# A change to a kernel

A Trainium2 kernel in raw Bass. Each change is traced through the code before it is run; then its result is given, and at the end why.

## The inputs

From the reference program:

~~~python
D_MODEL = 1024
BATCH = 1
SEQ = 512
DEPTH = 1
HEAD_DIM = 64
NSA_HEADS = 8
NSA_KV_GROUPS = 2
NSA_GROUP_SIZE = NSA_HEADS // NSA_KV_GROUPS
CMP_BLOCK = 32
CMP_STRIDE = 16
CMP_HIDDEN = 128
SEL_BLOCK = 64
SEL_TOP_N = 16
WINDOW = 512
Q_BLOCK = 128
FORCE_BONUS = 1.0e4
ROPE_THETA = 500000.0
ROPE_DIM = HEAD_DIM // 4
SGU_GROUPS = 4
SGU_CHUNK = 128
SGU_WIDTH = 512
SGU_GROUP_DIM = SGU_WIDTH // SGU_GROUPS
FFN_HIDDEN = -(-(8 * D_MODEL) // (3 * 256)) * 256
Q_WIDTH = NSA_HEADS * HEAD_DIM
KV_WIDTH = NSA_KV_GROUPS * HEAD_DIM
NSA_GATE_WIDTH = 3 * NSA_HEADS
MERGE_GATE_WIDTH = 2 * D_MODEL
IN_PROJ_WIDTH = Q_WIDTH + 6 * KV_WIDTH + NSA_GATE_WIDTH + 2 * SGU_WIDTH + MERGE_GATE_WIDTH
DEEPNORM_ALPHA = (2.0 * DEPTH) ** 0.25
DEEPNORM_BETA = (8.0 * DEPTH) ** -0.25
LN_EPS = 1e-5
NEG_INF = -1e30
kernel_name = "nsa_gmlp_hybrid_deepnorm"
~~~

The reference program's inputs, by name, type and shape:

~~~text
x: float32 [1, 512, 1024]
positions: int32 [1, 512]
w_in: float32 [1, 1024, 4376]
pe_ck: float32 [1, 32, 64]
w_ck1: float32 [1, 2048, 128]
w_ck2: float32 [1, 128, 64]
pe_cv: float32 [1, 32, 64]
w_cv1: float32 [1, 2048, 128]
w_cv2: float32 [1, 128, 64]
ln_sgu_g: float32 [1, 512]
ln_sgu_b: float32 [1, 512]
w_spatial: float32 [1, 4, 128, 128]
b_spatial: float32 [1, 4, 128]
w_branch_nsa: float32 [1, 512, 1024]
w_branch_sgu: float32 [1, 512, 1024]
w_out: float32 [1, 1024, 1024]
ln1_g: float32 [1, 1024]
ln1_b: float32 [1, 1024]
w_ffn_gate: float32 [1, 1024, 2816]
w_ffn_up: float32 [1, 1024, 2816]
w_ffn_down: float32 [1, 2816, 1024]
ln2_g: float32 [1, 1024]
ln2_b: float32 [1, 1024]
~~~

## The kernel

This version passes the check below. Parts that the changes do not touch are left out, as marked.

~~~python
def build_layer(nc, T):
    import math
    from contextlib import ExitStack
    import numpy as np
    import concourse.bass as bass
    from concourse import mybir
    fp32 = mybir.dt.float32
    f32r = mybir.dt.float32r
    i32 = mybir.dt.int32
    ALU = mybir.AluOpType
    ACT = mybir.ActivationFunctionType
    AX = mybir.AxisListType
    ds = bass.ds
    P = 128
    SEQ, D = T["x"].shape[1:]
    MT = SEQ // P
    KD = D // P
    DH = 64
    G, R = 2, 4
# ... lines 20 to 40 left out
    N_MERGE = 2 * D // 256
    U_BRANCH = U_FILL0 + N_MERGE - 2
    U_OUT = U_BRANCH + 4
    U_FFN = U_OUT + 4
    U_DOWN = U_FFN + FT
    U_SEVEN = U_FFN + 4
# ... lines 47 to 71 left out
    with ExitStack() as ctx:
        def sb(name, shape, dt, scope=ctx):
            return scope.enter_context(nc.sbuf_tensor(name, shape, dt))
        def sem(name):
            return ctx.enter_context(nc.semaphore(name))
        stage0 = sb("stage0", [P, 2048], fp32)
        lent = ExitStack()
        stage1 = sb("stage1", [P, 2048], fp32, lent)
        lent.close()
        vs = sb("vs", [P, 2048], f32r)
        stage = (stage0, stage1)
# ... lines 83 to 111 left out
        any_block = sb("any_block", [P, MT], fp32, first)
        pos_i = sb("pos_i", [P, MT], i32, first)
        pos_f = sb("pos_f", [P, MT], fp32, first)
        freq = sb("freq", [P, HALF], fp32, first)
        ang = sb("ang", [P, 2, MT, HALF], fp32, first)
        trig = sb("trig", [P, 2, MT, HALF], fp32, first)
        gates = sb("gates", [P, MT, G, R, 3], fp32, first)
        positional = ExitStack()
        pe_in = sb("pe_in", [16, 2, P], fp32, positional)
        positional.close()
        pch = sb("pch", [P, P], f32r, first)
        pcl = sb("pcl", [P, P], f32r, first)
        pe_t = sb("pe_t", [P, 2, 16], fp32, first)
        w2 = sb("w2", [P, 3, DH], fp32, first)
        w2h = sb("w2h", [P, 3, DH], f32r, first)
        w2l = sb("w2l", [P, 3, DH], f32r, first)
        hidh = sb("hidh", [P, G * NB], f32r, first)
        hidl = sb("hidl", [P, G * NB], f32r, first)
        hvh = sb("hvh", [P, G, PAIRS, NB], f32r, first)
        hvl = sb("hvl", [P, G, PAIRS, NB], f32r, first)
        nmax = sb("nmax", [P, 2, G], fp32, first)
        rsum = sb("rsum", [P, 2, G], fp32, first)
        rinv = sb("rinv", [P, 2, G], fp32, first)
        vstat = sb("vstat", [P, MT, 6], fp32, first)
        vmv = sb("vmv", [P, MT, 2], fp32, first)
        vrs = sb("vrs", [P, 4, MT], fp32, first)
        first.close()
        second = ExitStack()
        hid_sg = sb("hid_sg", [P, 2, SEQ], fp32, second)
        y = sb("y", [P, MT, D], fp32, second)
        lng = sb("lng", [P, 2, D], fp32, second)
        lnb = sb("lnb", [P, 2, D], fp32, second)
        stat = sb("stat", [P, MT, 2, 6], fp32, second)
# ... lines 145 to 150 stand in the diff
        second_h = sb("second_h", [P, 2048], f32r, early)
        second_l = sb("second_l", [P, 2048], f32r, early)
        first_h = sb("first_h", [P, 2048], f32r, early)
        first_l = sb("first_l", [P, 2048], f32r, early)
        early.close()
        fact = sb("fact", [P, FT, SEQ], fp32, second)
        second.close()
        raw = arena[:, :].rearrange("p (c m n) -> p c m n", c=5, m=MT)
        q_raw, kva, v_raw, u_raw = raw[:, 0], raw[:, 1], raw[:, 2], raw[:, 4]
        kvb = arena[:, 6144:6144 + MT * N_KVB].rearrange("p (m n) -> p m n", m=MT)
        kvb_end = 6144 + MT * N_KVB
        hid = arena[0:G * NB, kvb_end:kvb_end + 256].rearrange("p (c h) -> p c h", c=2)
        cmax = arena[:, kvb_end + 256:kvb_end + 288]
        csum_f = arena[:, kvb_end + 288:kvb_end + 320]
        csum = csum_f.rearrange("p (g m k) -> p g m k", g=G, m=MT)
        mask = arena[:, 7680:8192]
        x_sb = arena[:, 4096:8192].rearrange("p (m c) -> p m c", m=MT)
        merge = arena[:, 0:16 * SEQ].rearrange("p (f t) -> p f t", f=16)
        pc_flat = pcmp[:, :, :, :, :].rearrange("p a b c d -> p (a b c d)")
        turns, tmp_b = [pc_flat[:, P + 64 * i:P + 64 * i + 64].rearrange("p (a m j) -> p a m j", a=2, m=MT)
                        for i in range(2)]
        rope_t = pc_flat.rearrange("p (t m h j) -> p t m h j", t=4, m=MT, h=8)
        tok2 = pc_flat.rearrange("p (c g t) -> p c g t", c=2, g=G)
        flat = prob[:, :, :, :].rearrange("p a b c -> p a (b c)").rearrange(
            "p c (j g n) -> p c j g n", j=16, g=G)
        sct = pc_flat.rearrange("p (g t) -> p g t", g=G)
        kz = [t[:, 0:G * PAIRS * P].rearrange("p (g k n) -> p g k n", g=G, k=PAIRS) for t in (pth, ptl)]
        kz_diag = [[t[:, 512 * g:512 * g + PAIRS * (P + NB)].rearrange("p (k n) -> p k n", k=PAIRS)[:, :, 0:NB]
                    for g in range(G)] for t in (pth, ptl)]
        flath = oth[:, :, :].rearrange("p a b -> p (a b)").rearrange("p (c e) -> p c e", c=2)
        flatl = otl[:, :, :].rearrange("p a b -> p (a b)").rearrange("p (c e) -> p c e", c=2)
        def att(t, off, n):
            return t[:, off:off + n]
# ... lines 184 to 194 left out
        hth = ath[:, :].rearrange("p (k s) -> p k s", k=KD)
        htl = atl[:, :].rearrange("p (k s) -> p k s", k=KD)
        late_h, late_l = ath[:, 0:2048], atl[:, 0:2048]
        def raw_quads(b, ks, f):
            return stage[b][:, :].rearrange("p (k n) -> p k n", k=8)[:, ks, P * f:P * f + P]
# ... lines 200 to 213 left out
        ps = ctx.enter_context(nc.psum_tensor("ps", [P, 8, 512], fp32))
        PT0, O0, M0 = 2, 4, 6
        def ring(t, slot):
            return t[slot][:, :] if t is stage else t[:, slot, :]
# ... lines 218 to 226 left out
        def arrived(u):
            if u < U_FILL0:
                return u % 2, 32 * (u // 2)
            if u <= U_BRANCH:
                return 0, 32 * (U_FILL0 // 2 - 1) + 32 * (u - U_FILL0 + 1)
            return u % 2, 32 * (u // 2) + LATE[u % 2]
        def late_count(u, slot):
            return 16 * (u - slot) + LATE[slot]
        w_arrived = [sem("w_arrived0"), sem("w_arrived1")]
        w_hi, w_lo, w_used = sem("w_hi"), sem("w_lo"), sem("w_used")
# ... lines 237 to 249 left out
        op_hi, op_lo = sem("op_hi"), sem("op_lo")
        pe_tr, pe_ok = sem("pe_tr"), sem("pe_ok")
        flat_ok = sem("flat_ok")
        w2_hi, w2_lo = sem("w2_hi"), sem("w2_lo")
        hid_ok, hid_tr, hid_hi, hid_lo = sem("hid_ok"), sem("hid_tr"), sem("hid_hi"), sem("hid_lo")
        kz_zero, sct_done = sem("kz_zero"), sem("sct_done")
        sct_out = [sem("sct_out0"), sem("sct_out1")]
        cmp_done, cmp_hi, cmp_lo = sem("cmp_done"), sem("cmp_hi"), sem("cmp_lo")
        sc_done, sc_max, sc_exp, pcmp_ok = sem("sc_done"), sem("sc_max"), sem("sc_exp"), sem("pcmp_ok")
        gates_ok = sem("gates_ok")
        gelu_ok, vsq_in, vsq_ok, vln_ok = sem("gelu_ok"), sem("vsq_in"), sem("vsq_ok"), sem("vln_ok")
        vh_ok, vl_ok = sem("vh_ok"), sem("vl_ok")
        wt_done, wt_hi, wt_lo = sem("wt_done"), sem("wt_hi"), sem("wt_lo")
        mix_done, sgu_ok = sem("mix_done"), sem("sgu_ok")
        merge_half = sem("merge_half")
        merge_out = sem("merge_out")
        s_done, s_max, s_exp, rinv_ok = sem("s_done"), sem("s_max"), sem("s_exp"), sem("rinv_ok")
        p_ok = [sem("p_ok0"), sem("p_ok1")]
        pt_done, pt_hi, pt_lo = sem("pt_done"), sem("pt_hi"), sem("pt_lo")
        pv_done, o_hi, o_lo = sem("pv_done"), sem("o_hi"), sem("o_lo")
        o_top, o_end, vz_zero, vs_ok = sem("o_top"), sem("o_end"), sem("vz_zero"), sem("vs_ok")
        st_done, st_hi, st_lo = sem("st_done"), sem("st_hi"), sem("st_lo")
        sig_ok = sem("sig_ok")
        br_done, br_prod = sem("br_done"), sem("br_prod")
        mg_ok, mg_hi, mg_lo = sem("mg_ok"), sem("mg_hi"), sem("mg_lo")
        x2_arrived, ln_arrived = sem("x2_arrived"), sem("ln_arrived")
        var_ok, sq_ok = sem("var_ok"), sem("sq_ok")
        h_ok = [sem("h_ok0"), sem("h_ok1")]
        ht_done, ht_hi, ht_lo = sem("ht_done"), sem("ht_hi"), sem("ht_lo")
        ffn_half, silu_ok, fact_ok = sem("ffn_half"), sem("silu_ok"), sem("fact_ok")
        t_raw, t_hi, t_lo = sem("t_raw"), sem("t_hi"), sem("t_lo")
        mix_s1, mix_s2, mix_s3, mix_s4 = [sem(f"mix_s{k}") for k in range(1, 5)]
        quad_hi, quad_lo = sem("quad_hi"), sem("quad_lo")
# ... lines 283 to 288 stand in the diff
        STEPS = [(qt, g, pr, br) for qt in TILE_ORDER for g in range(G) for pr in range(2) for br in range(3)]
        N_STEPS = len(STEPS)
        SOFT_STEPS = [a for a in range(N_STEPS) if STEPS[a][3] < 2]
        SOFT = {a: s for s, a in enumerate(SOFT_STEPS)}
        PT_BANKS = [1 - pr if br == 2 else (qt + 2) // 2 for qt, g, pr, br in STEPS]
        PT_BEFORE = [sum(PT_BANKS[:a]) for a in range(N_STEPS + 1)]
        N_FILL = N_MERGE - 2
        PIECES = N_FILL * 2 * KD
        share = [FILL_SHARE[STEPS[i][0] if i < N_STEPS else -1] * FILL_BRANCH[i % 3] for i in range(N_STEPS + 3)]
        FILL_AT = [FILL_FIRST + round((PIECES - FILL_FIRST) * sum(share[:i]) / sum(share)) for i in range(N_STEPS + 4)]
        def fills_done(i):
            return FILL_AT[i] // KD
        QUARTERS = [[] for _ in range(N_STEPS + 3)]
        for v in range(N_FILL - 1):
            end = next(i for i in range(N_STEPS + 3) if fills_done(i + 1) >= 2 * v + 2)
            for quarter in range(4):
                at = end - end % 3 + 2 + 3 * (quarter // 2)
                QUARTERS[min(at, N_STEPS + 2)].append((U_FILL0 + v + 2, quarter))
        class Steps:
            def __init__(self, eng, s):
                self.eng, self.s, self.n = eng, s, 0
            def later(self, ins):
                ins.then_inc(self.s, 1)
                self.n = self.n + 1
            def __call__(self, ins):
                self.later(ins)
                self.eng.wait_ge(self.s, self.n)
        @block.sync
        def _(sp):
            def load(u, slot, parts, lo=None):
                sp.wait_ge(w_lo, u - 1 if lo is None else lo)
                for dst, src in parts:
                    sp.dma_start(dst, src).then_inc(w_arrived[slot], 16)
            def rows4(d, slot, kh, col, n):
                s = w4(stage, slot, n)
                return [(s[:, 2 * i:2 * i + 2, :], d[:, 4 * kh + 2 * i:4 * kh + 2 * i + 2, ds(col, n)])
                        for i in range(2)]
            def rows8(d, slot, col):
                s = w8(stage, slot)
                return [(s[:, 4 * i:4 * i + 4, :], d[:, 4 * i:4 * i + 4, ds(col, 256)]) for i in range(2)]
            for k in range(KD):
                sp.dma_start(x_sb[:, :, P * k:P * k + P], x_d[:, :, P * k:P * k + P]).then_inc(x_arrived[k], 16)
                sp.dma_start(w4(stage, k // 4)[:, k % 4, :], w_in_d[:, k, C_Q:C_Q + 512]).then_inc(q_arrived[k], 16)
# ... lines 332 to 347 left out
            def rows16(d, slot):
                s = w16(stage, slot)
# ... lines 350 to 357 left out
            def nsa_rows(col):
                s = w4(stage, 0)
                return [(s[DH * g:DH * g + DH, :, :], nsa_d[g][:, :, ds(col, 512)]) for g in range(G)]
            load(U_BRANCH, 0, nsa_rows(0), U_BRANCH)
            sp.wait_ge(pv_done, N_STEPS)
            load(U_BRANCH + 1, 1, rows4(sgu_d, 1, 0, 0, 512))
            load(U_BRANCH + 2, 0, nsa_rows(512))
            load(U_BRANCH + 3, 1, rows4(sgu_d, 1, 0, 512, 512))
# ... lines 366 to 374 left out
            with sp.Fori(0, FT // 2) as i:
                load(2 * i + U_FFN, 0, rows8(gate_d, 0, 256 * i))
                load(2 * i + U_FFN + 1, 1, rows8(up_d, 1, 256 * i))
            def down(j, slot):
                s = w2d(stage, slot)
# ... lines 380 to 396 left out
        def _(pool):
# ... lines 398 to 414 left out
            for i in range(2):
                for m in range(MT):
                    step(pool.tensor_scalar(ang[:, i, m, :], freq[:, :], pos_f[:, m:m + 1], None, ALU.mult))
                step(pool.tensor_scalar(turns[:, i], ang[:, i], 1.0 / (2 * math.pi), 0.25 * i, ALU.mult, ALU.add))
            step(pool.tensor_scalar(turns[:, :], turns[:, :], MAGIC, None, ALU.add))
            step(pool.tensor_scalar(turns[:, :], turns[:, :], -MAGIC, None, ALU.add))
            for part in (PI_1, PI_2, PI_3):
                step(pool.tensor_scalar(tmp_b[:, :], turns[:, :], -part, None, ALU.mult))
                step(pool.tensor_tensor(ang[:, :], ang[:, :], tmp_b[:, :], ALU.add))
            step(pool.tensor_scalar(ang[:, 1], ang[:, 1], math.pi / 2, None, ALU.add))
# ... lines 425 to 446 left out
            for col in (0, 2 * P):
# ... lines 448 to 450 left out
                step(pool.tensor_tensor(k[..., HALF:2 * HALF], t[2], t[3], ALU.add))
# ... lines 452 to 454 left out
            step(pool.tensor_tensor(q_heads[..., HALF:2 * HALF], t[2], t[3], ALU.add))
# ... lines 456 to 460 left out
            pool.tensor_tensor(k[..., HALF:2 * HALF], t[2], t[3], ALU.add).then_inc(roped, 1)
            pool.wait_ge(pe_ok, 1)
            for c, tok in ((0, tok_k), (1, tok_v)):
                step(pool.memset(flat[:, c, :, :, NCB:NB], 0.0))
                pool.wait_ge(tok, 4)
                for g in range(G):
                    src = tok2[:, c, g, :].rearrange("p (n j) -> p j n", j=8)
                    for jh in range(2):
                        step(pool.tensor_tensor(
                            flat[:, c, 8 * jh:8 * jh + 8, g, 0:NCB], src[:, :, jh:jh + NCB],
                            pe_t[:, c, 8 * jh:8 * jh + 8].rearrange("p (j n) -> p j n", n=1).broadcast_to([P, 8, NCB]),
                            ALU.add))
                src = flat[:, c].rearrange("p j g n -> p (j g n)")
                step(pool.tensor_copy(flath[:, c, :], src))
                pool.tensor_tensor(flatl[:, c, :], src, flath[:, c, :].bitcast(fp32),
                                   ALU.subtract).then_inc(flat_ok, 1)
            pool.wait_ge(vln_ok, MT)
            pool.memset(vz[:, :, :, :, :].rearrange("p a b c d -> p (a b c d)").bitcast(fp32), 0.0).then_inc(vz_zero, 1)
            pool.wait_ge(w_lo, U_MERGE1 + 1)
            for br, v in ((0, kva[:, :, 3 * P:4 * P]), (1, kvb[:, :, P:2 * P])):
                for g in range(G):
                    src = v[:, :, DH * g:DH * g + DH]
                    hi = v_t[:, br, :, g, g, :]
                    step(pool.tensor_copy(hi, src))
                    pool.tensor_tensor(v_t[:, br, :, g, 1 - g, :], src, hi.bitcast(fp32),
                                       ALU.subtract).then_inc(vs_ok, 1)
            for i in range(N_STEPS + 3):
                if i - 1 in SOFT:
                    a = SOFT[i - 1]
                    n = P * (STEPS[i - 1][0] + 1)
                    pool.wait_ge(rinv_ok, a + 1)
                    pool.tensor_scalar(prob[:, a % 2, 1, 0:n], prob[:, a % 2, 1, 0:n], rinv[:, a % 2, 1:2], None,
                                       ALU.mult).then_inc(p_ok[1], 1)
                if i % 12 == 2 and 14 <= i < N_STEPS:
                    n = i // 12
                    qt = TILE_ORDER[n - 1]
                    pool.wait_ge(o_top, PAIRS * n)
                    pool.tensor_tensor(otl[:, :, P * qt:P * qt + P], otop[:, :, :], obot[:, :, :],
                                       ALU.add).then_inc(o_lo, 1)
            def mix_first(n, b, again=True):
                pool.wait_ge(w_arrived[b], late_count(n + U_SEVEN, b))
                if again:
                    pool.wait_ge(quad_lo, 3 * n - 1)
                pool.tensor_tensor(quads(mix, 0), raw_quads(b, K0, 1), raw_quads(b, K1, 1),
                                   ALU.add).then_inc(mix_s1, 1)
            def mix_third(n, b):
# ... lines 507 to 512 stand in the diff
            mix_first(1, 1)
            mix_third(1, 1)
            with pool.Fori(1, N_SEVEN // 2) as j:
                for b in range(2):
                    mix_first(2 * j + b, b)
                    mix_third(2 * j + b, b)
        @block.scalar
        def _(act):
            def split(u, slot, n=2048):
                came, count = arrived(u)
                act.wait_ge(w_arrived[came], count)
                act.wait_ge(w_used, u - 1)
                act.copy(wh[:, slot, 0:n], stage[came][:, 0:n]).then_inc(w_hi, 1)
            def late_split(u, slot):
                act.wait_ge(w_arrived[slot], 16 * (u - slot) + LATE[slot])
                act.wait_ge(w_used, u - 1)
                act.copy(wh[:, slot, :], stage[slot][:, :]).then_inc(w_hi, 1)
            def hi(dst, src):
                return act.copy(dst, src)
            for k in range(KD):
                act.wait_ge(xt_done, k + 1)
                hi(xh[:, k, :], ps[:, 4 + k % 4, :]).then_inc(xt_hi, 1)
                act.wait_ge(q_arrived[k], 16)
                hi(w4(wh, k // 4)[:, k % 4, :], w4(stage, k // 4)[:, k % 4, :]).then_inc(
                    quarter_hi if k % 4 < 3 else w_hi, 1)
            def take_rows(c, dst, n, m):
                act.wait_ge(rows_done, 3 * c + m + 1)
                act.copy(dst[:, m, :], ps[:, m, 0:n]).then_inc(raw_act, 1)
            def chunk(u, c, dst, n, n_next=2048, both=True):
                split(u + 2, 0, n_next)
                for m in (0, 2):
                    take_rows(c, dst, n, m)
# ... lines 545 to 566 left out
            def operand_hi(t):
                act.wait_ge(tr_done, t + 1)
                bank = ps[:, 4 + t % 4, :]
                if t < 4:
                    for shifted in range(2):
                        for g in range(G):
                            of, to = rows_of(g), rows_of(g ^ shifted)
                            hi(k_t(ath, t - 2, g)[to, :], bank[of, :]).then_inc(op_hi, 1)
                else:
                    for h in range(2):
                        r = rows_of(h)
                        act.mul(q_t((t - 4) // 2)[r, 2 * (t % 2) + h, :], bank[r, :], -SCALE).then_inc(op_hi, 1)
# ... lines 579 to 585 left out
            hi(w2h[:, :, :], w2[:, :, :]).then_inc(w2_hi, 1)
# ... lines 587 to 593 left out
            def take_merge(f, u, second):
                if second:
# ... lines 596 to 606 left out
            def hidden_hi(c):
                act.wait_ge(hid_tr, c + 1)
                src = ps[:, 2 + c, 256:256 + G * NB]
                if c == 0:
                    hi(hidh[:, :], src).then_inc(hid_hi, 1)
                else:
                    hi(hvh[:, :, :, :], each_head(src)).then_inc(hid_hi, 1)
# ... lines 614 to 618 left out
            hi(wth[:, :, :].rearrange("p g t -> p (g t)"), ps[:, 5, :]).then_inc(wt_hi, 1)
# ... lines 620 to 622 left out
            for g in range(G):
                act.mul(kz_diag[0][g], ps[:, 2, NB * g:NB * g + NB].rearrange("p (k n) -> p k n", k=1).broadcast_to(
# ... lines 625 to 630 left out
            hi(oth[:, :, :], v_raw).then_inc(vh_ok, 1)
# ... lines 632 to 637 left out
            for j in range(PAIRS):
                for g in range(G):
                    r = slice(NB * j, NB * j + NB)
                    hi(vz[r, g, j, g, :], ps[r, 3, DH * g:DH * g + DH]).then_inc(cmp_hi, 1)
# ... lines 642 to 646 left out
            def take_o(w):
# ... lines 648 to 654 left out
                hi(oth[r, 2 * pr:2 * pr + 2, P * qt:P * qt + P],
# ... lines 656 to 658 left out
            for i in range(N_STEPS + 3):
                if 2 <= i < N_STEPS + 2:
# ... lines 661 to 664 left out
                    for b in range(PT_BANKS[a]):
                        act.wait_ge(pt_done, PT_BEFORE[a] + b + 1)
                        w = min(512, n - 512 * b)
                        if STEPS[a][3] == 2:
                            hi(pch[:, :], ps[:, PT0, 0:P]).then_inc(pt_hi, 1)
                        else:
                            hi(pth[:, 512 * b:512 * b + w], ps[:, PT0 + b, 0:w]).then_inc(pt_hi, 1)
# ... lines 672 to 685 left out
                for u, quarter in QUARTERS[i]:
                    if quarter == 0:
                        act.wait_ge(w_arrived[0], arrived(u)[1])
                        act.wait_ge(w_used, u - 1)
                    part = slice(512 * quarter, 512 * quarter + 512)
                    last = act.copy(wh[:, u % 2, part], stage[0][:, part])
                    last.then_inc(quarter_hi if quarter < 3 else w_hi, 1)
            for k in range(4):
                act.wait_ge(st_done, k + 1)
                hi(sgh[:, k, :], ps[:, 4 + k, :]).then_inc(st_hi, 1)
            act.wait_ge(merge_out, 16)
            for f in (0, 8, 4, 12):
                if f == 8:
                    late_split(U_BRANCH + 1, 1)
                act.activation(merge[:, f:f + 4, :], merge[:, f:f + 4, :], ACT.Sigmoid).then_inc(sig_ok, 1)
            with act.Fori(0, 2) as c:
                late_split(2 * c + U_BRANCH + 2, 0)
                for f in range(4):
                    act.wait_ge(mg_ok, 4 * c + f + 1)
                    act.copy(xh[:, ds(4 * c + f, 1), :], merge[:, ds(4 * c + f, 1), :]).then_inc(mg_hi, 1)
                late_split(2 * c + U_BRANCH + 3, 1)
            def split_to(dst, u, slot, used):
                act.wait_ge(w_arrived[slot], arrived(u)[1])
                act.wait_ge(w_used, used)
                act.copy(dst, stage[slot][:, :]).then_inc(w_hi, 1)
            late_split(U_OUT + 2, 0)
            late_split(U_OUT + 3, 1)
            split_to(first_h[:, :], U_FFN, 0, U_BRANCH)
            def root(k):
                m = k % MT
                act.wait_ge(var_ok, k + 1)
                act.activation(nrm[:, m, 1:2], nrm[:, m, 0:1], ACT.Sqrt).then_inc(sq_ok, 1)
            def ht_hi_of(m):
                act.wait_ge(ht_done, m + 1)
# ... lines 720 to 726 stand in the diff
            root(2)
            split_to(wh[:, 0, :], U_FFN + 2, 0, U_OUT + 3)
            ht_hi_of(2)
            root(3)
            ht_hi_of(3)
            split_to(wh[:, 1, :], U_FFN + 3, 1, U_FFN)
            def t_hi_of(k, q):
                act.wait_ge(t_raw, k + 1)
                hi(t_quad(xh, q), t_raw_quad(q)).then_inc(t_hi, 1)
            def silu_rows(i):
                u = 2 * i + U_FFN
                for f in range(2):
                    if f == 0:
                        act.wait_ge(ffn_half, 2 * i + 1)
                    else:
# ... lines 742 to 749 stand in the diff
            silu_rows(1)
            def mix_hi(n, pair):
                act.wait_ge((mix_s2, mix_s4)[pair], n + 1)
                if pair:
                    act.wait_ge(mix_s3, n + 1)
                hi(quads(wh, 2 + 2 * pair, 2), quads(mix, 2 * pair, 2)).then_inc(quad_hi, 1)
            def raw_hi(n, b):
                act.wait_ge(w_arrived[b], late_count(n + U_SEVEN, b))
                hi(quads(wh, 0, 2), raw_quads(b, K01, 0)).then_inc(quad_hi, 1)
            def last_hi(n, b):
                act.wait_ge(w_used, n + U_SEVEN)
                hi(quads(wh, 6), raw_quads(b, K1, 1)).then_inc(w_hi, 1)
            def prod_out(n):
                act.wait_ge(prod_done, 5 * n + 1)
                act.copy(part_sum[:, 0, :], ps[:, 0, 0:256]).then_inc(prod_copy, 1)
            def silu_sums(n, f):
                act.wait_ge(sum_ok, 2 * n + f + 1)
                act.activation(hid_sg[:, f, :], hid_sg[:, f, :], ACT.Silu).then_inc(silu_ok, 1)
            def seven(n, b, begin=False, end=False):
                if not begin:
                    act.wait_ge(prod_read, 4 * n - 2)
                prod_out(n)
                if not end:
                    act.wait_ge(prod_done, 5 * n + 2)
                    raw_hi(n + 1, 1 - b)
                if not end:
                    act.wait_ge(prod_done, 5 * n + 3)
                    mix_hi(n + 1, 0)
                if b == 0:
                    silu_sums(n, 0)
                if not end:
                    act.wait_ge(prod_done, 5 * n + 5)
                    mix_hi(n + 1, 1)
# ... lines 783 to 791 left out
            hi(spare_quad(wh), fact[:, 0, :]).then_inc(tile0_hi, 1)
# ... lines 793 to 801 left out
            act.wait_ge(w_arrived[0], late_count(U_DOWN, 0))
# ... lines 803 to 805 left out
            hi(wh[:, 0, 0:1024], stage[0][:, 0:1024]).then_inc(quad_hi, 1)
            act.wait_ge(prod_done, 5 * n + 3)
            hi(wh[:, 0, 1024:2048], stage[0][:, 1024:2048]).then_inc(w_hi, 1)
            hi(ah[:, 0, 1, :], fact[:, 1, :]).then_inc(a_hi, 1)
# ... lines 810 to 819 left out
            split_to(late_h, U_DOWN + N_DOWN - 2, 1, U_DOWN)
            tiles_hi(N_DOWN - 2, 2)
            tiles_hi(N_DOWN - 1, 3)
            split_to(wh[:, 1, :], U_DOWN + N_DOWN - 1, 0, U_DOWN + N_DOWN - 3)
# ... lines 824 to 826 left out
        def _(dve):
            step = Steps(dve, dve_step)
            def split(u, slot, n=2048):
                dve.wait_ge(w_hi, u + 1)
                dve.tensor_tensor(wl[:, slot, 0:n], stage[slot][:, 0:n], wh[:, slot, 0:n].bitcast(fp32),
                                  ALU.subtract).then_inc(w_lo, 1)
            def fill_split(u):
                dve.wait_ge(w_hi, u + 1)
                dve.tensor_tensor(wl[:, u % 2, :], stage[0][:, :], wh[:, u % 2, :].bitcast(fp32),
                                  ALU.subtract).then_inc(w_lo, 1)
            def lo(dst, src, h):
                return dve.tensor_tensor(dst, src, h.bitcast(fp32), ALU.subtract)
            for k in range(KD):
                dve.wait_ge(xt_hi, k + 1)
                lo(xl[:, k, :], ps[:, 4 + k % 4, :], xh[:, k, :]).then_inc(xt_lo, 1)
                if k % 4 < 3:
                    dve.wait_ge(quarter_hi, 3 * (k // 4) + k % 4 + 1)
                else:
                    dve.wait_ge(w_hi, k // 4 + 1)
                lo(w4(wl, k // 4)[:, k % 4, :], w4(stage, k // 4)[:, k % 4, :], w4(wh, k // 4)[:, k % 4, :]).then_inc(
                    quarter_lo if k % 4 < 3 else w_lo, 1)
# ... lines 848 to 864 left out
            def operand_lo(t):
                bank = ps[:, 4 + t % 4, :]
                if t < 4:
                    dve.wait_ge(op_hi, 4 * (t - 1))
                    for shifted in range(2):
                        for g in range(G):
                            of, to = rows_of(g), rows_of(g ^ shifted)
                            lo(k_t(atl, t - 2, g)[to, :], bank[of, :], k_t(ath, t - 2, g)[of, :]).then_inc(op_lo, 1)
# ... lines 873 to 887 left out
            lo(w2l[:, :, :], w2[:, :, :], w2h[:, :, :]).then_inc(w2_lo, 1)
# ... lines 889 to 898 left out
            dve.tensor_scalar(vrs[:, 0, :], vmv[:, :, 1], EPS, None, ALU.add).then_inc(vsq_in, 1)
            def normalise_v():
# ... lines 901 to 904 left out
                step(dve.tensor_scalar(vrs[:, 3, :], vrs[:, 3, :], -0.5, 1.5, ALU.mult, ALU.add))
                step(dve.tensor_tensor(vrs[:, 3, :], vrs[:, 3, :], vrs[:, 2, :], ALU.mult))
                for m in range(MT):
                    step(dve.scalar_tensor_tensor(out=v_raw[:, m, :], in0=v_raw[:, m, :], scalar=vmv[:, m, 0:1],
                                                  in1=ln_g[:, :], op0=ALU.subtract, op1=ALU.mult))
                    dve.scalar_tensor_tensor(out=v_raw[:, m, :], in0=v_raw[:, m, :], scalar=vrs[:, 3, m:m + 1],
                                             in1=ln_b[:, :], op0=ALU.mult, op1=ALU.add).then_inc(vln_ok, 1)
            def hidden_lo(c):
                dve.wait_ge(hid_hi, c + 1)
                src = ps[:, 2 + c, 256:256 + G * NB]
                if c == 0:
                    lo(hidl[:, :], src, hidh[:, :]).then_inc(hid_lo, 1)
                else:
                    lo(hvl[:, :, :, :], each_head(src), hvh[:, :, :, :]).then_inc(hid_lo, 1)
            split(U_CV, 0)
            dve.wait_ge(wt_hi, 1)
            lo(wtl[:, :, :].rearrange("p g t -> p (g t)"), ps[:, 5, :],
# ... lines 922 to 932 left out
            lo(otl[:, :, :], v_raw, oth[:, :, :]).then_inc(vl_ok, 1)
# ... lines 934 to 937 left out
            for j in range(PAIRS):
                for g in range(G):
                    r = slice(NB * j, NB * j + NB)
                    dve.wait_ge(cmp_hi, G + G * (j + 1))
                    lo(vz[r, g, j, 1 - g, :], ps[r, 3, DH * g:DH * g + DH], vz[r, g, j, g, :]).then_inc(cmp_lo, 1)
            dve.wait_ge(masks_ready, 4)
            for g in range(G):
                dve.wait_ge(sc_done, g + 1)
                step(dve.tensor_tensor(pcmp[:, g], ps[:, g, :].rearrange("p (m k n) -> p m k n", m=MT, k=PAIRS),
                                       cbias[:, :, :].rearrange("p m (k n) -> p m k n", k=1).broadcast_to(
                                           [P, MT, PAIRS, NB]), ALU.add))
# ... lines 949 to 954 left out
            for gs in range(4):
                dve.wait_ge(mix_done, gs + 1)
                uv = u_raw[:, :, P * gs:P * gs + P]
                dve.scalar_tensor_tensor(out=uv, in0=ps[:, 2 + gs, :].rearrange("p (n c) -> p n c", n=MT),
                                         scalar=bsp[:, gs:gs + 1], in1=uv, op0=ALU.add,
                                         op1=ALU.mult).then_inc(sgu_ok, 1)
            def weigh_cmp(part):
                if part == 0:
                    dve.wait_ge(sc_exp, 1)
                    step(dve.tensor_reduce(csum_f, rows, AX.X, ALU.add))
# ... lines 965 to 984 left out
            def lo_prob(a):
                n = 2 * P * (STEPS[a][0] + 1)
                for b in range(PT_BANKS[a]):
                    dve.wait_ge(pt_hi, PT_BEFORE[a] + b + 1)
                    part = slice(512 * b, min(512 * b + 512, n))
                    if STEPS[a][3] == 2:
                        lo(pcl[:, :], ps[:, PT0, 0:P], pch[:, :]).then_inc(pt_lo, 1)
                    else:
                        lo(ptl[:, part], ps[:, PT0 + b, 0:part.stop - part.start], pth[:, part]).then_inc(pt_lo, 1)
            def first_fill(part):
                u, cols = U_FILL0 + 1, slice(*((0, 512), (512, 1024), (1024, 2048))[part])
                dve.wait_ge(w_hi, u + 1)
                last = lo(wl[:, u % 2, cols], stage[0][:, cols], wh[:, u % 2, cols])
                if part == 2:
                    last.then_inc(w_lo, 1)
            def lo_quarter(u, quarter):
                if quarter < 3:
                    dve.wait_ge(quarter_hi, 6 + 3 * (u - U_FILL0 - 2) + quarter + 1)
                else:
                    dve.wait_ge(w_hi, u + 1)
                part = slice(512 * quarter, 512 * quarter + 512)
                last = lo(wl[:, u % 2, part], stage[0][:, part], wh[:, u % 2, part])
                if quarter == 3:
                    last.then_inc(w_lo, 1)
            for i in range(N_STEPS + 3):
                if i - 1 in SOFT:
                    norm_prob(i - 1)
                if i in SOFT:
# ... lines 1013 to 1016 left out
                    for hh in range(2):
                        dve.wait_ge(s_done, 2 * a + hh + 1)
                        dve.tensor_tensor_reduce(out=prob[:, a % 2, hh, 0:n], in0=ps[:, hh, 0:n], in1=mask[:, SEQ - n:SEQ],
                                                 scale=1.0, scalar=-NEG, op0=ALU.add, op1=ALU.min,
# ... lines 1021 to 1028 left out
                if i >= 5 and i % 3 == 2:
# ... lines 1030 to 1033 left out
                    lo(otop[r, 2 * pr:2 * pr + 2, :], ps[r, O0 + w % 2, 0:2 * P].rearrange("p (k t) -> p k t", k=2),
                       oth[r, 2 * pr:2 * pr + 2, P * qt:P * qt + P]).then_inc(o_top, 1)
                    if qt == TILE_ORDER[-1]:
                        dve.wait_ge(o_top, w + 1)
                        dve.tensor_tensor(otl[r, 2 * pr:2 * pr + 2, P * qt:P * qt + P], otop[r, 2 * pr:2 * pr + 2, :],
                                          obot[r, 2 * pr:2 * pr + 2, :], ALU.add).then_inc(o_end, 1)
# ... lines 1040 to 1043 left out
            for k in range(4):
                dve.wait_ge(st_hi, k + 1)
                lo(sgl[:, k, :], ps[:, 4 + k, :], sgh[:, k, :]).then_inc(st_lo, 1)
            split(U_BRANCH + 1, 1)
            with dve.Fori(0, 2) as c:
                dve.wait_ge(sig_ok, 2 * c + 2)
                for f in range(4):
                    if f < 3:
                        dve.wait_ge(br_done, 6 * c + f + 1)
                    else:
                        dve.wait_ge(w_used, 2 * c + U_BRANCH + 1)
                    gt = merge[:, ds(4 * c + f, 1), :]
                    dve.tensor_tensor(gt, gt, ps[:, f:f + 1, :], ALU.mult).then_inc(br_prod, 1)
                split(2 * c + U_BRANCH + 2, 0)
                for f in range(4):
                    if f < 3:
                        dve.wait_ge(br_done, 6 * c + 3 + f + 1)
                    else:
                        dve.wait_ge(w_used, 2 * c + U_BRANCH + 2)
                    gn, gt = merge[:, ds(4 * c + f, 1), :], merge[:, ds(4 * c + f + 8, 1), :]
                    dve.tensor_tensor(gt, gt, ps[:, 4 + f:5 + f, :], ALU.mult).then_inc(br_prod, 1)
                    dve.wait_ge(br_prod, 8 * c + 4 + f + 1)
                    dve.tensor_tensor(gn, gn, gt, ALU.add).then_inc(mg_ok, 1)
                    dve.wait_ge(mg_hi, 4 * c + f + 1)
                    dve.tensor_tensor(xl[:, ds(4 * c + f, 1), :], gn, xh[:, ds(4 * c + f, 1), :].bitcast(fp32),
                                      ALU.subtract).then_inc(mg_lo, 1)
                split(2 * c + U_BRANCH + 3, 1)
            def split_to(dst, src_h, u, slot):
                dve.wait_ge(w_hi, u + 1)
                lo(dst, stage[slot][:, :], src_h).then_inc(w_lo, 1)
            def moments(m, half):
                return dve.bn_stats(stat[:, m, half, :], y[:, m, 512 * half:512 * half + 512])
            def add_rows(m, half, bank):
                ym = y[:, m, 512 * half:512 * half + 512]
                return dve.scalar_tensor_tensor(out=ym, in0=ym, scalar=ALPHA, in1=ps[:, bank, :], op0=ALU.mult,
                                                op1=ALU.add)
            def variance(m, groups=None):
# ... lines 1081 to 1086 stand in the diff
                def centre(quarter):
                    c = slice(256 * quarter, 256 * quarter + 256)
# ... lines 1089 to 1094 stand in the diff
                centre(1)
                dve.wait_ge(dve_step, at)
                step.later(dve.scalar_tensor_tensor(out=t, in0=r, scalar=v, in1=r, op0=ALU.mult, op1=ALU.mult))
                at = step.n
                centre(2)
                dve.wait_ge(dve_step, at)
                step.later(dve.tensor_scalar(t, t, -0.5, 1.5, ALU.mult, ALU.add))
                at = step.n
                centre(3)
                dve.wait_ge(dve_step, at)
                step(dve.tensor_tensor(t, t, r, ALU.mult))
                for half in range(2):
# ... lines 1107 to 1117 stand in the diff
                if m < 3:
                    dve.wait_ge(rows_done, 15 + m + 1)
                else:
                    dve.wait_ge(w_used, U_OUT + 2)
                add_rows(m, 0, m).then_inc(mg_lo, 1)
                dve.wait_ge(mg_lo, KD + m + 1)
                moments(m, 0)
            split(U_OUT + 3, 1)
            split_to(first_l[:, :], first_h[:, :], U_FFN, 0)
            dve.wait_ge(ln_arrived, 64)
            for m in range(MT):
                if m < 3:
                    dve.wait_ge(rows_done, 18 + m + 1)
                else:
                    dve.wait_ge(w_used, U_FFN)
                add_rows(m, 1, m).then_inc(mg_lo, 1)
# ... lines 1134 to 1147 stand in the diff
                                       h_quad(htl, ks, half).bitcast(fp32), ALU.add))
            def differ(out, x, z):
                dve.tensor_tensor(t_raw_quad(out), t_raw_quad(x), t_raw_quad(z), ALU.subtract).then_inc(t_raw, 1)
            dve.wait_ge(ht_lo, MT)
            whole(2, K0, 1)
            whole(0, K0, 0)
            differ(0, 2, 0)
            whole(1, K1, 1)
            differ(2, 1, 2)
            dve.wait_ge(t_raw, 2)
            differ(1, 1, 0)
            whole(3, K1, 0)
            dve.wait_ge(t_raw, 3)
            differ(3, 3, 1)
            def rows_of_fact(i):
                for f in range(2):
                    dve.wait_ge(silu_ok, 2 * i + f + 1)
                    if f == 0:
                        dve.wait_ge(ffn_half, 2 * i + 2)
                    else:
                        dve.wait_ge(w_used, 2 * i + U_FFN + 2)
                    dve.tensor_tensor(fact[:, ds(2 * i + f, 1), :], hid_sg[:, f:f + 1, :], ps[:, 2 + f:3 + f, :],
                                      ALU.mult).then_inc(fact_ok, 1)
            rows_of_fact(0)
            split(U_FFN + 3, 1)
            for k, q in enumerate((0, 2, 1, 3)):
                dve.wait_ge(t_hi, k + 1)
                lo(t_quad(xl, q), t_raw_quad(q), t_quad(xh, q)).then_inc(t_lo, 1)
            def mix_second(n, b):
                dve.wait_ge(mix_s1, n + 1)
                dve.tensor_tensor(quads(mix, 1), quads(mix, 0), raw_quads(b, K0, 0), ALU.subtract).then_inc(mix_s2, 1)
            def mix_fourth(n, b):
                dve.wait_ge(mix_s2, n + 1)
                dve.tensor_tensor(quads(mix, 2), raw_quads(b, K1, 0), quads(mix, 1), ALU.subtract).then_inc(mix_s4, 1)
            def raw_lo(n, b):
                dve.wait_ge(quad_hi, 3 * n + 1)
                lo(quads(wl, 0, 2), raw_quads(b, K01, 0), quads(wh, 0, 2)).then_inc(quad_lo, 1)
            def mix_lo(n, pair):
                dve.wait_ge(quad_hi, 3 * n + 2 + pair)
                lo(quads(wl, 2 + 2 * pair, 2), quads(mix, 2 * pair, 2), quads(wh, 2 + 2 * pair, 2)).then_inc(quad_lo, 1)
            def last_lo(n, b):
                dve.wait_ge(w_hi, n + U_SEVEN + 1)
                lo(quads(wl, 6), raw_quads(b, K1, 1), quads(wh, 6)).then_inc(w_lo, 1)
# ... lines 1191 to 1196 left out
            def sum_11(n, b):
# ... lines 1198 to 1201 left out
                dve.tensor_tensor(tile_half(n, b, 0, 0), first, prod(1), ALU.add).then_inc(prod_read, 1)
            def sums_shared(n, b, begin=False):
# ... lines 1204 to 1206 left out
                dve.tensor_tensor(shared, first, prod(5), ALU.add).then_inc(prod_read, 1)
                dve.wait_ge(prod_read, 4 * n + 2)
                dve.tensor_tensor(tile_half(n, b, 1, 1), shared, prod(4), ALU.add).then_inc(prod_read, 1)
            def sum_12(n, b):
                dve.wait_ge(prod_done, 5 * n + 4)
                dve.wait_ge(prod_read, 4 * n + 3)
                dve.tensor_tensor(tile_half(n, b, 0, 1), tile_half(n, b, 1, 1), prod(6), ALU.add).then_inc(sum_ok, 1)
            def sum_22(n, b):
# ... lines 1215 to 1217 left out
                dve.tensor_tensor(half, half, prod(7), ALU.add)
                dve.tensor_tensor(tile_half(n, b, 1, 0), shared, prod(7), ALU.add).then_inc(prod_read, 1)
            def sum_21(n, b):
# ... lines 1221 to 1223 left out
                dve.tensor_tensor(half, half, prod(2), ALU.add).then_inc(sum_ok, 1)
# ... lines 1225 to 1253 left out
            lo(spare_quad(wl), fact[:, 0, :], spare_quad(wh)).then_inc(tile0_lo, 1)
# ... lines 1255 to 1264 left out
            def first_down(part):
                if part:
                    dve.wait_ge(w_hi, U_DOWN + 1)
# ... lines 1268 to 1270 left out
                return lo(wl[:, 0, cols], stage[0][:, cols], wh[:, 0, cols])
# ... lines 1272 to 1278 left out
            first_down(1).then_inc(w_lo, 1)
            dve.wait_ge(a_hi, 1)
            lo(al[:, 0, 1, :], fact[:, 1, :], ah[:, 0, 1, :]).then_inc(a_lo, 1)
# ... lines 1282 to 1291 left out
            split_to(late_l, late_h, U_DOWN + N_DOWN - 2, 1)
            tiles_lo(N_DOWN - 2, 2)
            tiles_lo(N_DOWN - 1, 3)
            split_to(wl[:, 1, :], wh[:, 1, :], U_DOWN + N_DOWN - 1, 0)
# ... lines 1296 to 1303 left out
        def _(pe):
# ... lines 1305 to 1327 left out
            for k in range(KD):
# ... lines 1329 to 1333 left out
                else:
                    pe.wait_ge(w_lo, k // 4 + 1)
# ... lines 1336 to 1343 left out
            def tokens(u, lh, ll, n, before, after=None):
                for kh in range(2):
                    pe.wait_ge(w_lo, u + kh + 1)
# ... lines 1347 to 1393 left out
            def merge_piece(u, piece, f):
                half, k = piece // KD, piece % KD
                if piece == 0:
                    pe.wait_ge(w_lo, u + 1)
# ... lines 1398 to 1404 left out
            def compress(c, u):
                pe.wait_ge(w_lo, u + 1)
# ... lines 1407 to 1537 left out
            with pe.Fori(0, 2) as c:
                for b, (oh, ol) in enumerate(((oth, otl), (sgh, sgl))):
                    pe.wait_ge(w_lo, 2 * c + U_BRANCH + b + 1)
# ... lines 1541 to 1556 left out
            def h_transposed(m):
                for h in h_ok:
                    pe.wait_ge(h, m + 1)
                if m >= 2:
                    pe.wait_ge(ht_lo, m - 1)
# ... lines 1562 to 1576 left out
            pe.wait_ge(w_lo, U_OUT + 3)
            last_rows(0, 0)
            last_rows(1, 0)
            pe.wait_ge(w_lo, U_OUT + 4)
# ... lines 1581 to 1588 left out
            def ffn_tile(b, f, gh, gl, tok=slice(0, SEQ)):
                for k in range(KD):
                    col = slice(P * f, P * f + P)
                    last = mm3(ps[:, 2 * b + f, tok], gh[:, k, col], gl[:, k, col], hth[:, k, tok], htl[:, k, tok],
                               k == 0, k == KD - 1)
                return last
            views = [tuple(t[:, :].rearrange("p (k n) -> p k n", k=8) for t in pair)
                     for pair in ((first_h, first_l), (second_h, second_l))]
            h_transposed_at = {(0, 1): 2, (1, 1): 3}
            pe.wait_ge(ht_lo, 2)
            for half in range(2):
                tok = slice(SEQ // 2 * half, SEQ // 2 * half + SEQ // 2)
                for b, (gh, gl) in enumerate(views):
                    if half == 0:
                        pe.wait_ge(w_lo, U_FFN + b + 1)
                        pe.wait_ge(mg_lo, KD + MT + 2 * b + 2)
                    elif b == 0:
                        pe.wait_ge(ht_lo, MT)
# ... lines 1607 to 1613 left out
            for b in range(2):
                pe.wait_ge(w_lo, U_FFN + 2 + b + 1)
# ... lines 1616 to 1622 left out
            def seven(n, begin=False):
# ... lines 1624 to 1626 left out
                product(0, 0, h_quad(hth, K0, 0), h_quad(htl, K0, 0)).then_inc(prod_done, 1)
                if not begin:
                    pe.wait_ge(prod_read, 4 * n - 3)
                product(1, 1, h_quad(hth, K1, 0), h_quad(htl, K1, 0)).then_inc(prod_done, 1)
# ... lines 1631 to 1638 left out
                product(4, 6, h_quad(hth, K1, 1), h_quad(htl, K1, 1)).then_inc(prod_done, 1)
                product(5, 7, t_quad(xh, 2), t_quad(xl, 2)).then_inc(prod_done, 1)
                pe.wait_ge(w_lo, n + U_SEVEN + 1)
# ... lines 1642 to 1656 left out
            def down_unit(j, slot):
                pe.wait_ge(w_lo, U_DOWN + 1 + j)
# ... lines 1659 to 1679 left out
            pe.wait_ge(w_lo, U_DOWN + 1)
# ... lines 1681 to 1692 left out
            for m in range(MT):
                order = ([(half, j) for half in range(2) for j in range(3)] if m else
                         [(half, j) for j in range(3) for half in range(2)])
                for half, j in order:
                    ring, dh, dl = late[j]
                    if m == 0 and half == 0:
                        pe.wait_ge(w_lo, U_DOWN + N_DOWN - 2 + j)
# ... lines 1700 to 1722 left out
~~~

## The check

Each version is built for the chip and then run in the instruction-level simulator with its race detector on. The run must end, and the outputs must be finite and agree with the reference within bounds. A version can fail by a data race, a semaphore race, a deadlock, NaN or inf, wrong values, a read of memory that it has not written, or a refusal by the build. The simulator fills memory that was never written with NaN and refuses most reads of bytes that still belong to an earlier tile. The race detector takes semaphore waits and drains, with what follows from them, as order. Queue order serves between TensorE's matmuls and transposes, except in the row-tile case below; on another engine it does not order a compute instruction's write after an earlier compute instruction's read, whatever the distance. It also counts as data races, when nothing orders them, two engines on one PSUM bank and 32-partition quadrant, reads included; two matmuls from different row tiles of one tiling mode into one bank and quadrant; and two Pool instructions in which different Q7 cores both read or both write the same 16 partitions, the cores being counted from each operand's start partition. A wait on an engine's compute instruction covers its earlier compute instructions. Most reads of SBUF or PSUM bytes last written under another tensor's name are refused, padding included.

## Change 1, to the kernel above

~~~diff
--- before.py
+++ after.py
@@ -145,6 +145,7 @@
         mv = sb("mv", [P, MT, 2], fp32, second)
         nrm = sb("nrm", [P, MT, 5], fp32, second)
         mix = sb("mix", [P, 4, 512], fp32, second)
+        scrap = sb("scrap", [P, 1], fp32, second)
         part_sum = sb("part_sum", [P, 2, 256], fp32, second)
         early = ExitStack()
         sb("fact_before", [P, FT - 16, SEQ], fp32, early)
@@ -283,6 +284,7 @@
         prod_done, prod_copy, prod_read, sum_ok = sem("prod_done"), sem("prod_copy"), sem("prod_read"), sem("sum_ok")
         tile0_hi, tile0_lo, tile0_used = sem("tile0_hi"), sem("tile0_lo"), sem("tile0_used")
         a_hi, a_lo = sem("a_hi"), sem("a_lo")
+        second_neg, second_in = sem("second_neg"), sem("second_in")
         rows_out = sem("rows_out")
         stored = sem("stored")
         block = ctx.enter_context(nc.Block())
@@ -507,6 +509,11 @@
                 pool.wait_ge(mix_s4, n + 1)
                 pool.tensor_tensor(quads(mix, 3), raw_quads(b, K0, 0), raw_quads(b, K0, 1),
                                    ALU.subtract).then_inc(mix_s3, 1)
+            pool.wait_ge(second_neg, 1)
+            pool.dma_start(second_l[:, :], stage[1][:, :], accum_op=ALU.add).then_inc(second_in, 16)
+            pool.wait_ge(second_in, 16)
+            pool.wait_ge(w_lo, U_FFN + 1)
+            pool.memset(scrap[:, :], 0.0).then_inc(w_lo, 1)
             pool.wait_ge(t_lo, 2)
             mix_first(0, 0, False)
             mix_third(0, 0)
@@ -720,7 +727,9 @@
                 hi(hth[:, :, P * m:P * m + P],
                    ps[:, 4 + 2 * (m % 2):6 + 2 * (m % 2), :].rearrange("p b (k t) -> p (b k) t", k=4)).then_inc(ht_hi, 1)
             root(0)
-            split_to(second_h[:, :], U_FFN + 1, 1, U_BRANCH)
+            act.wait_ge(w_arrived[1], arrived(U_FFN + 1)[1])
+            act.mul(second_l[:, :], stage[1][:, :], -1.0).then_inc(second_neg, 1)
+            hi(second_h[:, :], stage[1][:, :]).then_inc(w_hi, 1)
             root(1)
             ht_hi_of(0)
             ht_hi_of(1)
@@ -742,8 +751,8 @@
                         act.wait_ge(w_used, u + 1)
                     act.activation(hid_sg[:, f, :], ps[:, f, :], ACT.Silu).then_inc(silu_ok, 1)
             t_hi_of(0, 0)
+            silu_rows(0)
             t_hi_of(1, 2)
-            silu_rows(0)
             t_hi_of(2, 1)
             t_hi_of(3, 3)
             act.wait_ge(fact_ok, 2)
@@ -1081,6 +1090,11 @@
                 groups = stat[:, m, :, :] if groups is None else groups
                 step(dve.bn_aggr(mv[:, m, :], groups.rearrange("p a b -> p (a b)")))
                 dve.tensor_scalar(nrm[:, m, 0:1], mv[:, m, 1:2], EPS, None, ALU.add).then_inc(var_ok, 1)
+            def ht_lo_of(m):
+                dve.wait_ge(ht_hi, m + 1)
+                lo(htl[:, :, P * m:P * m + P],
+                   ps[:, 4 + 2 * (m % 2):6 + 2 * (m % 2), :].rearrange("p b (k t) -> p (b k) t", k=4),
+                   hth[:, :, P * m:P * m + P]).then_inc(ht_lo, 1)
             def norm(k):
                 ln, m = divmod(k, MT)
                 v, root, r, t = [nrm[:, m, c:c + 1] for c in range(4)]
@@ -1089,6 +1103,8 @@
                     step.later(dve.scalar_tensor_tensor(out=y[:, m, c], in0=y[:, m, c], scalar=mv[:, m, 0:1],
                                                         in1=lng[:, ln, c], op0=ALU.subtract, op1=ALU.mult))
                 centre(0)
+                if k == 2:
+                    ht_lo_of(1)
                 dve.wait_ge(sq_ok, k + 1)
                 step.later(dve.reciprocal(r, root))
                 at = step.n
@@ -1107,11 +1123,6 @@
                     c = slice(512 * half, 512 * half + 512)
                     dve.scalar_tensor_tensor(out=y[:, m, c], in0=y[:, m, c], scalar=t, in1=lnb[:, ln, c],
                                              op0=ALU.mult, op1=ALU.add).then_inc(h_ok[half], 1)
-            def ht_lo_of(m):
-                dve.wait_ge(ht_hi, m + 1)
-                lo(htl[:, :, P * m:P * m + P],
-                   ps[:, 4 + 2 * (m % 2):6 + 2 * (m % 2), :].rearrange("p b (k t) -> p (b k) t", k=4),
-                   hth[:, :, P * m:P * m + P]).then_inc(ht_lo, 1)
             dve.wait_ge(x2_arrived, 16)
             split(U_OUT + 2, 0)
             for m in range(MT):
@@ -1134,14 +1145,12 @@
                 dve.wait_ge(mg_lo, KD + MT + m + 1)
                 step(moments(m, 1))
                 variance(m)
-                if m == 2:
-                    split_to(second_l[:, :], second_h[:, :], U_FFN + 1, 1)
-                    ht_lo_of(1)
                 norm(m)
                 if m == 1:
                     ht_lo_of(0)
             ht_lo_of(2)
             ht_lo_of(3)
+            dve.wait_ge(w_lo, U_FFN + 2)
             split(U_FFN + 2, 0)
             def whole(q, ks, half):
                 step(dve.tensor_tensor(t_raw_quad(q), h_quad(hth, ks, half).bitcast(fp32),
~~~

### Trace

1. Hunks in order.
 - Line 145: new `scrap` [P,1] fp32 in scope `second`; later names in that scope move by a few bytes.
 - Line 283: semaphores `second_neg`, `second_in`.
 - Pool, 507: waits `second_neg`, issues an accumulating DMA from `stage[1]` into `second_l`, waits `second_in` 16, waits `w_lo` U_FFN+1, memsets `scrap` and increments `w_lo`.
 - ACT, 720: `split_to(second_h, U_FFN + 1, 1, U_BRANCH)` becomes a wait on `w_arrived[1]`, a mul by -1 into `second_l`, and a copy into `second_h` that increments `w_hi`.
 - ACT, 742: `silu_rows(0)` moves ahead of `t_hi_of(1, 2)`.
 - DVE, 1081 to 1107: `ht_lo_of` is defined earlier; `norm(2)` calls `ht_lo_of(1)` after `centre(0)`.
 - DVE, 1134: the DVE split of U_FFN+1 and the old `ht_lo_of(1)` go; a wait on `w_lo` U_FFN+2 comes in before `split(U_FFN + 2, 0)`.

2. `scrap`: 4 bytes of data per partition, written by the memset and never read. Growth is small, so no space sum is needed. All later names of the scope are addressed by name, so the shift changes no view. The first write by Pool comes after `second_neg`, which follows ACT's `root(0)` wait on `var_ok` 1, long after the first phase's users of those bytes. This closes.

3. Arithmetic: does `second_l` end as the low part? `act.mul(second_l, stage[1], -1.0)` writes f32r, the same dtype `second_h` gets from the copy. Rounding being symmetric in sign, it holds -hi. The DMA adds x, giving x - hi, which is what `lo(...)` formed. The result is right if the write rounds to f32r, as the kernel's own hi/lo scheme assumes.

4. Is the DMA legal? The source is fp32, the destination f32r, with `accum_op`. The Trainium skill's DMA page ties both accumulate and cast to the GpSimd path and counts a float32r destination as a cast; the issuer is `pool`. Each destination element is named once. The page also warns about an accumulate beside another access of the same bytes: the ACT mul writes them earlier and is awaited through `second_neg`, and PE reads them after `w_lo`. Whether the builder takes accumulate and cast together is not shown; a small doubt stays.

5. Values of `w_lo`. Before: the DVE made U_FFN+1 (first_l), then U_FFN+2 (second_l). Now the DVE makes U_FFN+1 with `split_to(first_l...)`, Pool waits for exactly that and makes U_FFN+2, and the DVE waits for U_FFN+2 before `split(U_FFN + 2, 0)` makes U_FFN+3. The increments from two engines are therefore in one chain, and no threshold can be met by the wrong one.

6. Deadlock over the new waits? ACT's mul needs `w_arrived[1]` for U_FFN+1, whose load waits `w_lo` U_FFN, made by `split(U_OUT + 3, 1)`. Pool then needs `w_lo` U_FFN+1, made by the DVE before its norm loop. The DVE's wait on U_FFN+2 sits after `ht_lo_of(3)`. ACT's path to `ht_hi_of(3)` waits on `w_used` U_OUT+3, `var_ok`, `ht_done` and the arrival of U_FFN+2 (load waits `w_lo` U_FFN+1). None of these needs U_FFN+2. No cycle.

7. `ht_lo_of(1)` inside `norm(2)`: it waits `ht_hi` 2. ACT runs `root(1)`, `ht_hi_of(0)`, `ht_hi_of(1)`, then `root(2)`, so `ht_hi` 2 needs only `ht_done` 2, from h of rows 1, which `norm(1)` finished. PE's `h_transposed(m)` waits `ht_lo` only from m = 2, with m - 1. `centre(0)` uses `step.later`, and `at = step.n` after the reciprocal still covers it. For k >= 4 the condition is false.

8. The silu swap: `silu_rows(0)` waits `ffn_half` 1 and `w_used` U_FFN+1, which PE reaches with the transposed h and the first and second pairs. PE's use of `xh` quads by `t_hi` comes in the products of `seven`, which are later. The DVE's `rows_of_fact(0)` precedes its `t_hi` waits. ACT's order changes but nothing PE needs for `silu_rows(0)` is behind it.

9. Removed waits. The old `split_to` on ACT waited `w_used` U_BRANCH; the earlier `split_to(first_h[:, :], U_FFN, 0, U_BRANCH)` in the same ACT stream already did. The old DVE `split_to(second_l...)` began with `dve.wait_ge(w_hi, u + 1)`, that is `w_hi` U_FFN+2. So each `w_lo` U_FFN+2 used to imply that ACT's copy into `second_h` had completed. Does Pool's increment still imply it? Pool waits `second_neg` 1, attached to the mul, which stands before the copy `hi(second_h[:, :], stage[1][:, :])`. A wait on an ACT instruction covers earlier ones, not that later one. `second_in` comes from the DMA, and `w_lo` U_FFN+1 comes from the DVE after `w_hi` U_FFN+1 (first_h). None follows the copy.

10. First user of `w_lo` U_FFN+2: PE, half 0, b = 1, reads `second_h`. It has already done `pe.wait_ge(ht_lo, 2)`. `ht_lo` comes from the DVE after `ht_hi` 1, incremented by ACT's `ht_hi_of(0)`, which stands after the copy into `second_h`. PE's read is ordered.

11. Second user: SP. In `sp.Fori(0, FT // 2)`, trip i = 0 loads U_FFN into slot 0 and U_FFN+1 into slot 1. Trip i = 1 calls `load(2 * i + U_FFN + 1, 1, ...)`, u = U_FFN+3: `sp.wait_ge(w_lo, u - 1)` is U_FFN+2, then the DMAs of `up_d` write `stage[1]`. Before it, slot 0's load waits only `w_lo` U_FFN+1. SP has no wait on `w_hi`, `ht_hi` or `ht_lo` here, and `load` shows only the one wait.

12. What does that write need to follow? Three reads of `stage[1]`: the mul (covered by `second_neg`), the accumulating DMA (covered by `second_in`), and the copy into `second_h` (covered by nothing, by step 9). The DVE's wait on `w_lo` U_FFN+2 orders only the DVE. Can another increment raise `w_lo` to U_FFN+2 later than the copy? Only Pool's memset makes that value. So the overwrite of `stage[1]` by U_FFN+3 is unordered with ACT's read. In time the copy would likely finish under the accumulate DMA, so values may well be right, but the detector counts semaphore order.

13. Weighing. The arithmetic, the semaphore chain and the moved blocks hold. The lost `w_hi` wait leaves ACT's read of `stage[1]` for `second_h` unordered against the SP load of U_FFN+3; this holds on every schedule under the detector's rule. A builder refusal of the accumulate into f32r is a lesser possibility. The forecast is a data race in SBUF on `stage1`.

Verdict before the run: it fails with a data race (chance of passing: 8 in 100).

### Result

The version failed with a data race.

~~~text
RaceCondition: Single-core race (core 0)
WRITE(stage1) without proper synchronization with prior op READ(stage1) which is Activation instruction #300, but this WRITE is only synchronized with Activation instructions through #299. The current op is SDMA packets on HWDGE queue of SP (qSPDynamicHW) engines 0,1,2,3,4,5,6,7,8,9,10,11,12,13,14,15 (#89 on engine 0).
Prior Instruction I-1244 : ACT TensorCopy out=[dt.float32r@second_h_set:[[2048, 128], [1, 2048]]] in=[dt.float32@stage1_set:[[2048, 128], [1, 2048]]]  update:S[w_hi]++1
Current Instruction I-210 :  SP DMACopy wait:S[w_lo]>=R[SP_tmp_207] out=[dt.float32@stage1_set:[[2048, 128], [256, 4], [1, 256]], R64[SP_bcreg0_lo:SP_bcreg0_hi]] in=[dt.float32@in_w_ffn_up_set:R[SP_tmp_199][[2816, 128], [360448, 4], [1, 256]], R64[SP_bcreg0_lo:SP_bcreg0_hi]] queue=qSPDynamicHW mode=Copy oob_is_err=True cce_op=AluOpType.bypass single_packet=False ant_dge_precooked=True  update:S[w_arrived1]+=16
~~~

## Trying a fix

Step 12 of the trace found this fault. The prior read, Activation #300, is the copy from `stage1` into `second_h`; coverage through #299 ends at the mul behind `second_neg`. The current write is SP's U_FFN+3 load into `stage1`. Pool must also await the copy's `w_hi`, U_FFN+2, before raising `w_lo`.

~~~diff
--- before.py
+++ after.py
@@ -514,4 +514,5 @@
             pool.wait_ge(second_in, 16)
             pool.wait_ge(w_lo, U_FFN + 1)
+            pool.wait_ge(w_hi, U_FFN + 2)
             pool.memset(scrap[:, :], 0.0).then_inc(w_lo, 1)
             pool.wait_ge(t_lo, 2)
~~~

The copy makes `w_hi` U_FFN+2, the count the removed DVE split awaited. With Pool waiting for it, `w_lo` U_FFN+2 follows all three reads of `stage1`, and SP's overwrite is ordered. The copy needs nothing from Pool, so no cycle arises, and the DMA may still run beside it. What remains is a fault hidden behind the first: values of the accumulate into `second_l`, or the moved `silu_rows(0)`. Both look sound. Chance of passing: 86 in 100.

The patched version passed the check.

The run confirms that the race is gone and no other fault shows; the patched version was not run on a chip. The patch cures the fault and keeps every part of the change; Pool's `w_lo` increment merely waits for the copy as well. The cause's "Pool must also await" is too strong: placing the copy before the mul, so that `second_neg` covers it, would also mend it. No hunk was tested alone.

## Why change 1 failed

The deciding rule is the check's semaphore order: a wait on an ACT instruction covers earlier ones only. The skill's overview agrees that engines synchronise only through semaphores.

Before the change, the DVE's `split_to(second_l[:, :], second_h[:, :], U_FFN + 1, 1)` made this `w_lo` value after its own `w_hi` wait, which kept the `up_d` load behind the copy.

On a chip nothing guarantees the order, but by the skill's timings the copy of 2048 columns takes about 1.9 µs after the mul, while the 1 MiB DMA takes about 4.4 µs, so damage is unlikely; not run.

The trace in hindsight. Step 9 decided it, by asking what the removed `w_hi` wait had carried; steps 11 and 12 followed it to the SP load. Step 6 is very likely wrong where it says "None of these needs U_FFN+2": `h_transposed_at` lists `h_transposed(3)` under the key (1, 1) of PE's loop, whose using lines are left out, and that likely falls after PE's `pe.wait_ge(w_lo, U_FFN + b + 1)` for b = 1, so `ht_done` 4 would need that count. There is still no cycle, because Pool makes the count without any wait on `ht_done`, `ht_hi` or `ht_lo`. Step 8's account of how PE reaches `w_used` U_FFN+1 rests on left-out lines. The patched version settles step 4's doubt about an accumulate into f32r and step 3's rounding assumption within the check's bounds, and bears out step 6's finding of no cycle. No second fault showed.

To carry over. When work moves off an engine and another instruction takes over its semaphore increment, list every wait the old producer held before incrementing, and check that the order each one gave to users of that count, including loads reusing the source buffer, still holds, through the new producer's waits or through another path.
